# A change to a kernel

A Trainium2 kernel in raw Bass. Each change is traced through the code before it is run; then its result is given, and at the end why.

## The inputs

From the reference program:

~~~python
D_MODEL = 1024
BATCH = 1
SEQ = 128
DEPTH = 2
DEC_BATCH = 1
DEC_SEQ = 1024
PAST_LEN = 128
GRID_W = 64
EPS = 1e-6
CHUNK = 64
Q_BLOCK = 128
MLA_HEADS = 4
Q_LORA = 256
KV_LORA = 128
NOPE_DIM = 64
ROPE_DIM = 32
MLA_V_DIM = 64
ROPE_BASE = 10000.0
MLA_SCALE = (NOPE_DIM + ROPE_DIM) ** -0.5
GLA_HEADS = 4
GLA_DK = 64
GLA_DV = 64
GLA_GATE_RANK = 16
GLA_TAU = 16.0
GDN_HEADS = 8
GDN_DK = 64
GDN_DV = 64
CONV_W = 3
N_EXPERTS = 16
EXPERT_FF = 1024
EC_CAPACITY = 2
MLA_W = MLA_HEADS * MLA_V_DIM
GLA_QK = GLA_HEADS * GLA_DK
GLA_W = GLA_HEADS * GLA_DV
GDN_QK = GDN_HEADS * GDN_DK
GDN_W = GDN_HEADS * GDN_DV
MIX_W = MLA_W + GLA_W + GDN_W
IN_SIZES = (Q_LORA, KV_LORA, ROPE_DIM,
            GLA_QK, GLA_QK, GLA_W, 2 * GLA_GATE_RANK, GLA_W,
            GDN_QK, GDN_QK, GDN_W, GDN_W, 2 * GDN_HEADS, 2 * GDN_HEADS)
IN_DIM = sum(IN_SIZES)
kernel_name = 'hybrid_mla_gla_gdn_ec_flow_step'
~~~

The reference program's inputs, by name, type and shape:

~~~text
x_prompt: float32 [1, 128, 1024]
x_sample: float32 [1, 1024, 1024]
cache_ckv: float32 [1, 2, 128, 128]
cache_krope: float32 [1, 2, 128, 32]
state_gla: float32 [1, 2, 2, 4, 64, 64]
state_gdn: float32 [1, 2, 2, 8, 64, 64]
c: float32 [1, 1024]
c_ctx: float32 [1024]
w_in: float32 [2, 1024, 3552]
mla_q_norm: float32 [2, 256]
mla_wq_b: float32 [2, 256, 384]
mla_kv_norm: float32 [2, 128]
mla_wkv_b: float32 [2, 128, 512]
gla_wg: float32 [2, 2, 16, 256]
gla_bg: float32 [2, 2, 256]
gla_out_norm: float32 [2, 64]
gdn_conv: float32 [2, 3, 1536]
gdn_a_log: float32 [2, 2, 8]
gdn_dt_bias: float32 [2, 2, 8]
gdn_out_norm: float32 [2, 64]
w_out: float32 [2, 1024, 1024]
w_mod: float32 [2, 1024, 6144]
b_mod: float32 [2, 6144]
sandwich_norms: float32 [2, 4, 1024]
w_router: float32 [2, 1024, 16]
w_e1: float32 [2, 16, 1024, 1024]
w_e3: float32 [2, 16, 1024, 1024]
w_e2: float32 [2, 16, 1024, 1024]
~~~

## The kernel

This version passes the check below. Parts that the changes do not touch are left out, as marked.

~~~python
from contextlib import ExitStack, contextmanager
import numpy as np
import concourse.bass as bass
from concourse import mybir
F32 = mybir.dt.float32
I32 = mybir.dt.int32
U32 = mybir.dt.uint32
ALU = mybir.AluOpType
ACT = mybir.ActivationFunctionType
AX = mybir.AxisListType
P = 128
D = 1024
KD = D // P
# ... lines 14 to 17 left out
ROWS = SEQ + DEC
TILES = ROWS // P
EPS = 1e-6
GRID_W = 64
H_MLA, NOPE, ROPE, VD = 4, 64, 32, 64
QL, KVL = 256, 128
# ... lines 24 to 26 left out
H_GLA, GK = 4, 64
# ... lines 28 to 30 left out
GQ = H_GLA * GK
DQ = H_GDN * GK
IN_DIM = 3552
C_QLAT, C_KVLAT, C_KROPE = 0, 256, 384
C_GQ, C_GK, C_GV, C_GLR, C_GZ = 416, 672, 928, 1184, 1216
C_DQ, C_DK, C_DV, C_DZ, C_DB, C_DA = 1472, 1984, 2496, 3008, 3520, 3536
E_N = 16
# ... lines 38 to 41 left out
CAP = CAP_S + CAP_P
# ... lines 43 to 53 left out
    def restart(self):
        self.count = 0
# ... lines 56 to 58 left out
    def sb(self, name, shape, dt=F32):
        return self.ctx.enter_context(self.nc.sbuf_tensor(f"{self.name}_{name}", shape, dt))
    def ps(self, name, shape, dt=F32):
        return self.ctx.enter_context(self.nc.psum_tensor(f"{self.name}_{name}", shape, dt))
    def sem(self, name):
        s = self.ctx.enter_context(self.nc.semaphore(f"{self.name}_{name}"))
        self.sems.append(s)
        if not name.endswith("_steps"):
            self.shared(len(self.sems)).sem_inc(s, 1)
        return s
# ... lines 69 to 76 left out
        st = Stage(nc, name, ctx)
# ... lines 78 to 91 left out
        loaded, zeroed, stored = st.sem("loaded"), st.sem("zeroed"), st.sem("stored")
        with st.block() as block:
            @block.vector
            def _(dve):
                dve.memset(B.zero[:], 0.0).then_inc(zeroed, 1)
                dve.memset(B.ones[:], 1.0).then_inc(zeroed, 1)
                dve.memset(B.eps[:], EPS).then_inc(zeroed, 1)
# ... lines 99 to 111 left out
COLS = [[(C_KVLAT, 160), (C_GLR, 32), (C_DB, 32)], [(C_DQ, 512)], [(C_DK, 512)], [(C_DV, 512)], [(C_GQ, 512)],
        [(C_GV, 256), (C_GZ, 256)], [(C_DZ, 512)], [(C_QLAT, 256)]]
WIDE = 4 * 512
def proj_row(t):
    return 1 if isinstance(t, int) and t == 0 else t * P + 2
# ... lines 117 to 125 left out
def front(nc, T, B, l):
# ... lines 127 to 129 left out
    GB, GL = 2 * H_GDN, 2 * GQ
# ... lines 131 to 140 left out
    with stage(nc, "front") as st:
# ... lines 142 to 147 left out
        row, bias = st.sb("row", [P, 512]), st.sb("bias", [P, 512])
        colT, gainT = st.sb("colT", [P, 2, 4, KD]), st.sb("gainT", [P, 2, KD])
        ss = st.sb("ss", [P, TILES])
# ... lines 151 to 154 left out
        wkv, bg, gain = st.sb("wkv", [P, 512]), st.sb("bg", [P, GL]), st.sb("gain", [P, KVL])
# ... lines 156 to 159 left out
        gates, alog, dt = st.sb("gates", [P, TILES, 2 * GB]), st.sb("alog", [P, GB]), st.sb("dt", [P, GB])
        eb, ab = st.sb("eb", [P, 2, TILES, GB]), st.sb("ab", [P, TILES, GB])
        acc, macc = st.ps("acc", [P, 2, 512]), st.ps("macc", [P, 512])
        tr = st.ps("tr", [P, 5, 512])
# ... lines 164 to 167 left out
        xhat = flat(keysT)[:, 0:3 * D].rearrange("p (s d) -> p s d", s=3)
        sq = flat(values)[:, 0:2 * D].rearrange("p (s d) -> p s d", s=2)
        ksq = flat(values)[:, 0:TILES * KVL].rearrange("p (t c) -> p t c", t=TILES)
        turned = tr[:, 0:4, :].rearrange("p (s b) (k c) -> p s (b k) c", s=2, c=P)
# ... lines 172 to 180 left out
        w_in, w_used = ([st.sem(f"{x}{s}") for s in range(2)] for x in ("w_in", "w_used"))
        mw_in, mw_used = [st.sem(f"mw_in{s}") for s in range(4)], st.sem("mw_used")
        stored, t_in, y_out = [st.sem(f"stored{i}") for i in range(3)], [st.sem(f"t_in{i}") for i in range(2)], [st.sem(f"y_out{i}") for i in range(2)]
        wc_in, la_out, side_out = [st.sem(f"wc_in{i}") for i in range(2)], [st.sem(f"la_out{i}") for i in range(2)], st.sem("side_out")
        exp_done, silu_done, mod_done, row_done, rs_done, xhat_done, tr_done, xm_done, prod_done, evicted = (st.sem(x) for x in (
            "exp_done", "silu_done", "mod_done", "row_done", "rs_done", "xhat_done", "tr_done", "xm_done", "prod_done", "evicted"))
# ... lines 187 to 192 left out
        asem, dsem, psem = st.sem("act_steps"), st.sem("dve_steps"), st.sem("pool_steps")
        with st.block() as block:
            @block.sync
            def _(sp):
# ... lines 197 to 251 left out
                def store_conv(i):
# ... lines 253 to 257 left out
                    dst = T["qkv"][3 * g * P:(3 * g + 3) * P, p * 512:(p + 1) * 512].rearrange("(t p) c -> p t c", p=P)
# ... lines 259 to 327 left out
            def _(pe):
                def turn(t):
                    pe.wait_ge(xhat_done, t + 2)
                    if t >= 2:
                        pe.wait_ge(xm_done, KD * (t - 1) + 1)
                    for k in range(KD):
                        mm = pe.transpose(turned[:, t % 2, k, :], xhat[:, t % 3, k * P:(k + 1) * P], B.ident)
                    mm.then_inc(tr_done, 1)
# ... lines 336 to 350 left out
                def unit(n, t):
                    U = n * TILES + t
                    size = sum(c for _, c in COLS[n])
# ... lines 354 to 396 left out
                turn(0)
                turn(1)
# ... lines 399 to 401 left out
                for t in range(TILES):
                    unit(0, t)
                    if t + 2 < TILES:
                        turn(t + 2)
# ... lines 406 to 412 left out
            @block.gpsimd
            def _(pool):
                own, step = psem, Steps()
                def conv(i):
# ... lines 417 to 420 left out
                    pool.wait_ge(t_in[s], taps_ready(i))
# ... lines 422 to 424 left out
                    pool.tensor_tensor(x[:, 0], x[:, 0], x[:, 2], ALU.add).then_inc(mixed, 1)
                for i in range(9):
                    conv(i)
            @block.scalar
            def _(act):
                own, step = asem, Steps()
                win = T["w_in"][l].rearrange("(k p) n -> p k n", p=P)
                def evict(n, t):
                    U = n * TILES + t
                    size = sum(c for _, c in COLS[n])
                    act.wait_ge(prod_done, U + 2)
                    if n == 0:
                        act.activation(c0[:, t, :], acc[:, U % 2, 0:size], ACT.Copy).then_inc(evicted, 1)
                    else:
                        v = U - TILES
# ... lines 440 to 446 stand in the diff
                            act.dma_start(T["proj"][r:r + P, at:at + k], out[:, b, c:c + k]).then_inc(stored[b], 16)
                            c += k
                    if t == TILES - 1 and n + 2 < len(COLS):
                        c = 0
                        for at, k in COLS[n + 2]:
                            act.dma_start(w[:, n % 2, :, c:c + k], win[:, :, at:at + k]).then_inc(w_in[n % 2], 16)
                            c += k
                act.wait_ge(cond_in, 33)
                act.activation(e[:], cond[:], ACT.Exp, scale=-1.0).then_inc(exp_done, 1)
                for t in range(TILES):
                    if t >= 2:
                        act.wait_ge(own, t - 1)
                    act.activation(sq[:, t % 2], B.x[:, t, :], ACT.Square, accum_out=ss[:, t:t + 1]).then_inc(own, step())
                act.wait_ge(own, step.n)
                act.activation(ss[:], ss[:], ACT.Ln, bias=B.eps[:, 0:1], scale=1.0 / D).then_inc(own, step())
                act.wait_ge(own, step.n)
                act.activation(ss[:], ss[:], ACT.Exp, scale=-0.5).then_inc(rs_done, 1)
                act.wait_ge(const_in, 16 * 8 + 1)
                act.activation(alog[:], alog[:], ACT.Exp).then_inc(own, step())
                for t in range(TILES):
                    evict(0, t)
                    act.wait_ge(evicted, t + 2)
                    act.activation(ksq[:, t, :], kin[:, t, :], ACT.Square, accum_out=krs[:, t:t + 1]).then_inc(own, step())
                act.wait_ge(own, step.n)
                act.activation(krs[:], krs[:], ACT.Ln, bias=B.eps[:, 0:1], scale=1.0 / KVL).then_inc(own, step())
                act.wait_ge(own, step.n)
                act.activation(krs[:], krs[:], ACT.Exp, scale=-0.5).then_inc(krs_done, 1)
                act.activation(eb[:, 0], ba[:, :, 0:GB], ACT.Exp, scale=-1.0).then_inc(e_done, 1)
                act.wait_ge(ba_done, 2)
                act.activation(eb[:, 1], ab[:], ACT.Exp, scale=-1.0).then_inc(e_done, 1)
                act.wait_ge(e_done, 3)
                act.activation(eb[:, 1], eb[:, 1], ACT.Ln, bias=B.ones[:, 0:1]).then_inc(ln_done, 1)
                def la_logs(t):
                    act.wait_ge(logit_v, t + 2)
                    act.activation(absl[:], absl[:], ACT.Exp, scale=-1.0).then_inc(own, step())
                    act.wait_ge(own, step.n)
                    act.activation(absl[:], absl[:], ACT.Ln, bias=B.ones[:, 0:1]).then_inc(labs_a, 1)
                def conv_silu(i):
                    x = taps[:, i % 2]
                    act.wait_ge(conv_done, i + 2)
                    if i >= 6:
                        act.activation(x[:, 1], x[:, 1], ACT.Silu).then_inc(sq_done, 1)
# ... lines 489 to 510 left out
            def _(dve):
# ... lines 512 to 519 left out
                def normalise(t):
                    if t == 0:
                        dve.wait_ge(rs_done, 2)
                    if t >= 3:
                        dve.wait_ge(tr_done, t - 3 + 2)
                    dve.tensor_scalar(xhat[:, t % 3], B.x[:, t, :], ss[:, t:t + 1], None, ALU.mult).then_inc(xhat_done, 1)
                def modulate(t):
                    c = 0 if t == 0 else 1
                    dve.wait_ge(tr_done, t + 2)
                    for k in range(KD):
                        dve.tensor_scalar(xmT[:, k, t * P:(t + 1) * P], turned[:, t % 2, k, :], B.scale[:, c, 0, k:k + 1],
                                          B.shift[:, c, 0, k:k + 1], ALU.mult, ALU.add).then_inc(xm_done, 1)
# ... lines 532 to 563 left out
                scaled = krs[:].unsqueeze(2).to_broadcast([P, TILES, KVL])
# ... lines 565 to 635 left out
                def head_norms(i):
                    x = taps[:, i % 2]
                    dve.wait_ge(sq_done, i + 2)
                    dve.tensor_reduce(hss[:], x[:, 0].rearrange("p t (h e) -> p (t h) e", e=GK), AX.X, ALU.add).then_inc(hss_done, 1)
                    dve.wait_ge(hrs_done, i + 2)
                    if i < 3:
                        dve.tensor_scalar(hss[:], hss[:], float(GK) ** -0.5, None, ALU.mult).then_inc(own, step())
                        dve.wait_ge(own, step.n)
                    y = x[:, 1].rearrange("p t (h e) -> p (t h) e", e=GK)
                    dve.tensor_tensor(y, y, hss[:].unsqueeze(2).to_broadcast([P, 3 * H_GDN, GK]), ALU.mult).then_inc(y_done, 1)
# ... lines 646 to 651 left out
CH = 64
GROUPS = 5
KEYS_W = 10 * P
def scan(nc, T, B, l):
    H, G, PR = H_GDN, H_GLA, H_GDN // 2
# ... lines 657 to 665 left out
    turn = {}
# ... lines 667 to 676 left out
    with stage(nc, "scan") as st:
# ... lines 678 to 691 left out
        RD = st.sb("RD", [P, 2, 4, 2, PR])
        eg = st.sb("eg", [P, 2, 3, 32])
        S = st.sb("S", [P, 2, 2, PR, GK])
# ... lines 695 to 703 left out
        pA, pR, ring = st.ps("pA", [P, 4, 512]), st.ps("pR", [P, 2, 512]), st.ps("ring", [P, 2, 512])
# ... lines 705 to 718 left out
        gainT, ss = st.sb("gainT", [P, 2]), st.sb("ss", [P, TILES])
        mx, top, den, rden = (st.sb(x, [P, 2]) for x in ("mx", "top", "den", "rden"))
# ... lines 721 to 724 left out
        asem = st.sem("act_steps")
        dec = qk[:, :, 0:DQ]
        ident, cumB, strB, m64, dsel = B.ident, B.masks[:, 2, :], B.masks[:, 3, :], B.half_mask, B.dsel
        qk_in, gl_in, s_in = (st.sem(x) for x in ("qk_in", "gl_in", "s_in"))
        gate_in, v_in = ([st.sem(f"{x}{i}") for i in range(2)] for x in ("gate_in", "v_in"))
# ... lines 730 to 735 left out
        RD_v, P_v, TT_v, VN_v, t1_v, s_v, o_v, gq_v, gA_v, sg_v = (st.sem(x) for x in (
            "RD_v", "P_v", "TT_v", "VN_v", "t1_v", "s_v", "o_v", "gq_v", "gA_v", "sg_v"))
# ... lines 738 to 741 left out
        dsem = st.sem("dve_steps")
# ... lines 743 to 745 left out
        before, after = [quad(0), quad(3)], [quad(1), quad(2)]
# ... lines 747 to 750 left out
        with st.block() as block:
# ... lines 752 to 1200 left out
                def turned(g, i, which, made, done):
                    act.wait_ge(made, halves[g][i] + 2)
                    act.activation(kq[:, which, 8 * i:8 * i + 8, :].rearrange("p j c -> p (j c)"), two_banks(i), ACT.Copy).then_inc(done, 1)
# ... lines 1204 to 1417 left out
            def _(dve):
                own, step = dsem, Steps()
                def state_gates(g):
                    dve.wait_ge(gate_in[g % 2], 64 * (g // 2) + 65)
                    for d in range(2):
                        src = la[half(d), g % 2, 0:chunks[g] * H].rearrange("p (m r a) -> p a m r", r=PR, a=2)
                        for a in range(2):
                            ins = dve.tensor_copy(RD[half(d), a, 0:chunks[g], d, :], src[:, a])
# ... lines 1426 to 1624 left out
                        attend(at + 12)
                        gla_state(h, 0)
                        gla_state(h, 1)
                    block_out(g)
                    if g:
                        attend(at + 13)
                        attend(at + 14)
                    settle()
def mixer_output(nc, T, B, l):
    W3 = 768
    NH = W3 // GK
    with stage(nc, "mixer") as st:
        wout = st.sb("wout", [P, KD, D])
# ... lines 1638 to 1695 stand in the diff
                sp.dma_start(ygain[:], T["sandwich_norms"][l, 1].partition_broadcast(P)).then_inc(gate_in, 16)
# ... lines 1697 to 1887 stand in the diff
    PER_BANK = 512 // CAP
    with stage(nc, "ffn") as st:
        w1, w3, w2 = (st.sb(x, [P, RING, KD, P]) for x in ("w1", "w3", "w2"))
        xe, xp = st.sb("xe", [P, D]), st.sb("xp", [CAP_P, D])
        g_idx, s_idx = st.sb("g_idx", [P, 2], I32), st.sb("s_idx", [P, 2], I32)
        xT = st.sb("xT", [P, 2, KD, CAP])
        en = st.sb("en", [P, 2, CAP])
        hT = st.sb("hT", [P, 2, CAP])
        yT = st.sb("yT", [P, KD, CAP])
        ye, yp = st.sb("ye", [P, D]), st.sb("yp", [CAP_P, D])
        row = st.sb("row", [P, ROWS])
        junk = st.sb("junk", [P, DEC])
        counts = st.sb("counts", [P, TILES, 3])
# ... lines 1901 to 1904 left out
        token, gate = st.sb("token", [P, 2, E_N + 2]), st.sb("gate", [P, 2, E_N + 2])
        acc, hb = st.ps("acc", [P, 3, 512]), st.ps("hb", [P, 2, 512])
        tr, trp = st.ps("tr", [P, D]), st.ps("trp", [P, 512])
        slot_s, slot_p = trp[:, 0:2], trp[0:CAP_P, 2:4]
        w_in = [st.sem(f"w_in{i}") for i in range(RING)]
        w_used = [st.sem(f"w_used{i}") for i in range(RING)]
        idx_done, turned, xT_done, h_prod, silu_done, h_done, yT_done = (
            st.sem(x) for x in ("idx_done", "turned", "xT_done", "h_prod", "silu_done", "h_done", "yT_done"))
# ... lines 1913 to 1915 left out
        zeroed, cleared, dsem = st.sem("zeroed"), st.sem("cleared"), st.sem("dve_steps")
        gathered, scattered = B.gathered, B.scattered
        part = lambda c: acc[:, c // PER_BANK, (c % PER_BANK) * CAP:(c % PER_BANK + 1) * CAP]
        def turns(eng, body):
            body(0, 0, True)
            body(1, 1, False)
            with eng.Fori(1, E_N // 2) as i:
                for s in range(2):
                    body(i * 2 + s, s, False)
        with st.block() as block:
            @block.sync
            def _(sp):
                for e in range(2):
                    sp.wait_ge(ranked, e + 1)
                    sp.dma_start(row[:], T["affT"][e:e + 1, :].to_broadcast([P, ROWS])).then_inc(row_in, 16)
                def body(e, s, first):
                    for j in range(KF):
                        r = j % RING
                        c = slice(j * P, (j + 1) * P)
                        sp.wait_ge(w_used[r], e * PER + j // RING + 1)
                        sp.dma_start(w1[:, r], T["w_e1"][l, bass.ds(e, 1), :, c].rearrange("a (k p) n -> p (a k) n", p=P)).then_inc(w_in[r], 16)
                        sp.dma_start(w3[:, r], T["w_e3"][l, bass.ds(e, 1), :, c].rearrange("a (k p) n -> p (a k) n", p=P)).then_inc(w_in[r], 16)
                        sp.dma_start(w2[:, r].rearrange("p k n -> p (k n)"), T["w_e2"][l, bass.ds(e, 1), c, :].rearrange("a p n -> p (a n)")).then_inc(w_in[r], 16)
                        if j == 1:
                            sp.wait_ge(ranked, e + 3)
                            sp.dma_start(row[:], T["affT"][bass.ds(e + 2, 1), :].to_broadcast([P, ROWS])).then_inc(row_in, 16)
# ... lines 1942 to 1944 left out
            def _(pool):
# ... lines 1946 to 1961 left out
                def body(e, s, first):
                    pool.wait_ge(turned, e + 2)
                    pool.wait_ge(idx_done, e + 3)
                    pool.sem_inc(passed, 1)
                    gather()
                    if not first:
                        scatter(e - 1)
# ... lines 1969 to 1972 left out
            def _(pe):
                def turn_x(e):
                    pe.wait_ge(gathered, l * ((E_N + 1) * 32) + (e * 32 + 32))
                    for k in range(KD):
                        pe.transpose(tr[:, k * P:(k + 1) * P], xe[:, k * P:(k + 1) * P], B.ident)
                    for k in range(KD):
                        mm = pe.transpose(trp[:, k * CAP_P:(k + 1) * CAP_P], xp[:, k * P:(k + 1) * P], B.ident[0:CAP_P, 0:CAP_P])
                    mm.then_inc(turned, 1)
# ... lines 1981 to 1998 left out
                def body(e, s, first):
# ... lines 2000 to 2038 left out
            def _(act):
# ... lines 2040 to 2042 left out
                def body(e, s, first):
# ... lines 2044 to 2049 left out
                    for b in (1, 2):
                        n = min(PER_BANK, KD - b * PER_BANK)
                        ins = act.activation(yT[:, b * PER_BANK:b * PER_BANK + n, :].rearrange("p k n -> p (k n)"), acc[:, b, 0:n * CAP], ACT.Copy)
# ... lines 2053 to 2055 left out
            def _(dve):
# ... lines 2057 to 2093 left out
                def modulate(e, s):
                    dve.wait_ge(turned, e + 2)
                    for k in range(KD):
                        dve.tensor_scalar(xT[:, s, k, 0:CAP_S], tr[:, k * P:(k + 1) * P], B.scale[:, 1, 1, k:k + 1], B.shift[:, 1, 1, k:k + 1], ALU.mult, ALU.add).then_inc(own, step())
                    tp = trp[:, 0:KD * CAP_P].rearrange("p (k n) -> p k n", n=CAP_P)
                    sc, sh = (a[:, 0, 1, :].unsqueeze(2).to_broadcast([P, KD, CAP_P]) for a in (B.scale, B.shift))
                    dve.tensor_tensor(xT[:, s, :, CAP_S:], tp, sc, ALU.mult).then_inc(own, step())
                    dve.wait_ge(own, step.n)
                    dve.tensor_tensor(xT[:, s, :, CAP_S:], xT[:, s, :, CAP_S:], sh, ALU.add).then_inc(xT_done, 1)
# ... lines 2103 to 2121 left out
                def body(e, s, first):
# ... lines 2123 to 2154 left out
def expert_residual(nc, T, B, l):
    G = 3
    with stage(nc, "resid") as st:
        y = st.sb("y", [P, TILES, D])
        sq = st.sb("sq", [P, G, D])
        rs = st.sb("rs", [P, TILES])
        gate, ygain = st.sb("gate", [P, 2, D]), st.sb("ygain", [P, D])
        gate_in = st.sem("gate_in")
        y_in, rs_done = [st.sem(f"y_in{g}") for g in range(TILES // G)], st.sem("rs_done")
        asem, dsem = st.sem("act_steps"), st.sem("dve_steps")
        with st.block() as block:
            @block.sync
            def _(sp):
                for c in range(2):
                    sp.dma_start(gate[:, c, :], T["mod"][c, 5 * D:6 * D].partition_broadcast(P)).then_inc(gate_in, 16)
                sp.dma_start(ygain[:], T["sandwich_norms"][l, 3].partition_broadcast(P)).then_inc(gate_in, 16)
                for t in range(TILES):
                    sp.dma_start(y[:, t], T["moe"][t * P:(t + 1) * P, :]).then_inc(y_in[t // G], 16)
            @block.scalar
            def _(act):
                own, step = asem, Steps()
                for g in range(TILES // G):
                    r = rs[:, g * G:(g + 1) * G]
                    act.wait_ge(y_in[g], 16 * G + 1)
                    for j in range(G):
                        act.activation(sq[:, j], y[:, g * G + j], ACT.Square, accum_out=rs[:, g * G + j:g * G + j + 1]).then_inc(own, step())
                    act.wait_ge(own, step.n)
                    act.activation(r, r, ACT.Ln, bias=B.eps[:, 0:1], scale=1.0 / D).then_inc(own, step())
                    act.wait_ge(own, step.n)
                    act.activation(r, r, ACT.Exp, scale=-0.5).then_inc(rs_done, 1)
# ... lines 2185 to 2199 left out
        stored = st.sem("stored")
        with st.block() as block:
            @block.sync
            def _(sp):
                sp.dma_start(T["y_prompt"][0], B.x[:, 0, :]).then_inc(stored, 16)
                sp.dma_start(T["y_sample"][0].rearrange("(t p) d -> p t d", p=P), B.x[:, 1:TILES, :]).then_inc(stored, 16)
                sp.wait_ge(stored, 33)
# ... lines 2207 to 2217 left out
    row, col = (t // GRID_W).astype(np.float32), (t % GRID_W).astype(np.float32)
# ... lines 2219 to 2234 left out
def build(nc, T, last_stage=99):
    with ExitStack() as ctx:
        B = Buffers()
        sb = lambda n, s: ctx.enter_context(nc.sbuf_tensor(n, s, F32))
        B.gathered = ctx.enter_context(nc.semaphore("gathered"))
        B.scattered = ctx.enter_context(nc.semaphore("scattered"))
        B.x = sb("x_res", [P, TILES, D])
        B.masks = sb("masks_sb", [P, 4, P])
        B.ident = B.masks[:, 0, :]
        B.rope = sb("rope_sb", [P, TILES, 2, ROPE // 2])
        B.ids = sb("ids_sb", [P, TILES + P + 2 + CH])
        B.dsel = B.ids[:, TILES + P:TILES + P + 2]
        B.half_mask = B.ids[:, TILES + P + 2:]
        B.zero = sb("zero", [P, 32])
        B.ones = sb("ones", [P, P])
        B.eps = sb("eps", [P, 1])
        B.scale = sb("scale", [P, 2, 2, KD])
        B.shift = sb("shift", [P, 2, 2, KD])
        B.aff = sb("aff", [P, TILES, E_N + 2])
# ... lines 2254 to 2270 left out
    arrays, T = {}, {}
    for name, a in {**inputs, **host_constants()}.items():
        arrays[f"in_{name}"] = np.ascontiguousarray(a)
        T[name] = nc.dram_tensor(f"in_{name}", arrays[f"in_{name}"].shape, F32, kind="ExternalInput").ap()
    for name, shape in OUTS:
        T[name] = nc.dram_tensor(f"out_{name}", shape, F32, kind="ExternalOutput").ap()
    for name, shape in SCRATCH:
        T[name] = nc.dram_tensor(f"scratch_{name}", shape, F32, kind="Internal").ap()
# ... lines 2279 to 2281 left out
~~~

## The check

Each version is built for the chip and then run in the instruction-level simulator with its race detector on. The run must end, and the outputs must be finite and agree with the reference within bounds. A version can fail by a data race, a semaphore race, a deadlock, NaN or inf, wrong values, a read of memory that it has not written, or a refusal by the build. The simulator fills memory that was never written with NaN and refuses most reads of bytes that still belong to an earlier tile.

## Change 1, to the kernel above

~~~diff
--- before.py
+++ after.py
@@ -440,7 +440,13 @@
                         b = v % 3
                         if v >= 3:
                             act.wait_ge(stored[b], stored_by(v - 3))
-                        act.activation(out[:, b, 0:size], acc[:, U % 2, 0:size], ACT.Copy).then_inc(evicted, 1)
+                        gates = {C_GZ: 256, C_DZ: 0}.get(COLS[n][-1][0], size)
+                        if 0 < gates < size:
+                            act.activation(out[:, b, 0:gates], acc[:, U % 2, 0:gates], ACT.Copy)
+                        if gates < size:
+                            act.activation(out[:, b, gates:size], acc[:, U % 2, gates:size], ACT.Silu).then_inc(evicted, 1)
+                        else:
+                            act.activation(out[:, b, 0:size], acc[:, U % 2, 0:size], ACT.Copy).then_inc(evicted, 1)
                         act.wait_ge(evicted, U + 2)
                         r, c = proj_row(t), 0
                         for at, k in COLS[n]:
@@ -1638,58 +1644,48 @@
         wr = st.sb("wr", [P, KD, E_N])
         gain = st.sb("gain", [P, 2, GK])
         gate, ygain = st.sb("gate", [P, 2, D]), st.sb("ygain", [P, D])
-        o = st.sb("o", [P, D])
-        ob, z = st.sb("ob", [P, W3]), st.sb("z", [P, W3])
-        ss = st.sb("ss", [P, NH])
-        rs = st.sb("rs", [P, 2])
-        oT = st.sb("oT", [P, KD, P])
-        sq = st.sb("sq", [P, D])
+        o = st.sb("o", [P, 2, D])
+        ob, z = st.sb("ob", [P, 2, W3]), st.sb("z", [P, 2, W3])
+        ss = st.sb("ss", [P, 2, NH])
+        rs = st.sb("rs", [P, 2, 2])
+        oT, xT = st.sb("oT", [P, 2, KD, P]), st.sb("xT", [P, 2, KD, P])
+        sq = st.sb("sq", [P, 2, D])
         branch = st.sb("branch", [P, D])
         xhat = st.sb("xhat", [P, 2, D])
-        xT = st.sb("xT", [P, KD, P])
-        mx, den = st.sb("mx", [P, 1]), st.sb("den", [P, 1])
-        ex = st.sb("ex", [P, E_N])
-        af = st.sb("af", [P, E_N + 2])
+        mx, den = st.sb("mx", [P, 2]), st.sb("den", [P, 2])
+        ex = st.sb("ex", [P, 2, E_N])
+        af = st.sb("af", [P, 2, E_N + 2])
         affT = st.sb("affT", [E_N + 2, ROWS])
-        tr, acc, xtr = st.ps("tr", [P, KD, P]), st.ps("acc", [P, D]), st.ps("xtr", [P, KD, P])
+        acc, ring = st.ps("acc", [P, 2, D]), st.ps("ring", [P, 2, 4, P])
         lg, at = st.ps("lg", [P, 512]), st.ps("at", [P, 512])
-        w_in, t_in, zsilu_done, ss_done, rs_done, o_done, o_turned, oT_done, y_prod = (st.sem(x) for x in (
-            "w_in", "t_in", "zsilu_done", "ss_done", "rs_done", "o_done", "o_turned", "oT_done", "y_prod"))
-        yrs_done, branch_done, x_done, xrs_done, xhat_done, x_turned, xT_done, logits = (st.sem(x) for x in (
-            "yrs_done", "branch_done", "x_done", "xrs_done", "xhat_done", "x_turned", "xT_done", "logits"))
-        max_done, exp_done, aff_done, aff_turned, affT_done, all_stored = (st.sem(x) for x in (
-            "max_done", "exp_done", "aff_done", "aff_turned", "affT_done", "all_stored"))
-        stored = [st.sem("stored0"), st.sem("stored1")]
-        gate_in = st.sem("gate_in")
+        c_in, w_in, r_in, gate_in = (st.sem(x) for x in ("c_in", "w_in", "r_in", "gate_in"))
+        t_in, stored = ([st.sem(f"{x}{i}") for i in range(2)] for x in ("t_in", "stored"))
         x_in = [st.sem(f"x_in{g}") for g in range(3)]
-        asem, dsem = st.sem("act_steps"), st.sem("dve_steps")
-        def turns(eng, body):
-            body(0, 0)
-            body(1, 1)
-            with eng.Fori(1, (TILES - 3) // 2) as i:
-                for s in range(2):
-                    body(i * 2 + s, s)
-            for t in range(TILES - 3, TILES + 2):
-                body(t, t % 2)
-        def has(t, n=0):
-            return not isinstance(t, int) or 0 <= t + n < TILES
+        heads_v, heads_p, o_v, o_p, oT_a, y_p, y_a, y_r, acc_v, x_v, x_a, x_r = (st.sem(x) for x in (
+            "heads_v", "heads_p", "o_v", "o_p", "oT_a", "y_p", "y_a", "y_r", "acc_v", "x_v", "x_a", "x_r"))
+        xhat_v, x_p, xT_v, lg_p, mx_v, ex_a, af_v, at_p, at_v, all_stored = (st.sem(x) for x in (
+            "xhat_v", "x_p", "xT_v", "lg_p", "mx_v", "ex_a", "af_v", "at_p", "at_v", "all_stored"))
+        dsem, psem = st.sem("dve_steps"), st.sem("pool_steps")
+        power = st.sb("power", [P, NH])
+        def has(t):
+            return 0 <= t < TILES
         with st.block() as block:
             @block.sync
             def _(sp):
-                for dst, src in ((wout[:], T["w_out"][l].rearrange("(k p) n -> p k n", p=P)),
-                                 (wr[:], T["w_router"][l].rearrange("(k p) n -> p k n", p=P)),
-                                 (gain[:, 0, :], T["gla_out_norm"][l].partition_broadcast(P)),
-                                 (gain[:, 1, :], T["gdn_out_norm"][l].partition_broadcast(P))):
-                    sp.dma_start(dst, src).then_inc(w_in, 16)
                 def load(t):
-                    row = t * P if isinstance(t, int) else sp.snap(t * P)
-                    prow = proj_row(t) if isinstance(t, int) else sp.snap(t * P + 2)
-                    R, Q = bass.ds(row, P), bass.ds(prow, P)
-                    sp.wait_ge(o_turned, t + 1)
-                    for dst, src in ((o[:, 0:256], T["mla_out"][R, :]), (o[:, 256:], T["scan_f"][R, :]), (ob[:], T["scan_b"][R, :]),
-                                     (z[:, 0:GQ], T["proj"][Q, C_GZ:C_DQ]), (z[:, GQ:], T["proj"][Q, C_DZ:C_DB])):
-                        sp.dma_start(dst, src).then_inc(t_in, 16)
+                    s, r = t % 2, t * P
+                    q = proj_row(t)
+                    if t >= 2:
+                        sp.wait_ge(o_p, 2 * (t - 2) + 3)
+                    for dst, src in ((o[:, s, 0:256], T["mla_out"][r:r + P, :]), (o[:, s, 256:], T["scan_f"][r:r + P, :]), (ob[:, s], T["scan_b"][r:r + P, :]),
+                                     (z[:, s, 0:GQ], T["proj"][q:q + P, C_GZ:C_DQ]), (z[:, s, GQ:], T["proj"][q:q + P, C_DZ:C_DB])):
+                        sp.dma_start(dst, src).then_inc(t_in[s], 16)
                 load(0)
+                sp.dma_start(gain[:, 0, :], T["gla_out_norm"][l].partition_broadcast(P)).then_inc(c_in, 16)
+                sp.dma_start(gain[:, 1, :], T["gdn_out_norm"][l].partition_broadcast(P)).then_inc(c_in, 16)
+                wo = T["w_out"][l].rearrange("(k p) n -> p k n", p=P)
+                for k in range(0, KD, 2):
+                    sp.dma_start(wout[:, k:k + 2], wo[:, k:k + 2]).then_inc(w_in, 16)
                 load(1)
                 for c in range(2):
                     sp.dma_start(gate[:, c, :], T["mod"][c, 2 * D:3 * D].partition_broadcast(P)).then_inc(gate_in, 16)
@@ -1697,191 +1693,206 @@
                 xs = T["xs"].rearrange("(t p) d -> p t d", p=P)
                 for g in range(3):
                     sp.dma_start(B.x[:, 3 * g:3 * g + 3, :], xs[:, 3 * g:3 * g + 3, :]).then_inc(x_in[g], 16)
-                def body(t, s):
-                    if not has(t):
-                        return
-                    row = t * P if isinstance(t, int) else sp.snap(t * P)
-                    if has(t, 2):
-                        load(t + 2)
-                    sp.wait_ge(xhat_done, t + 2)
-                    sp.dma_start(T["xhat"][bass.ds(row, P), :], xhat[:, s]).then_inc(stored[s], 16)
-                turns(sp, body)
-                sp.wait_ge(affT_done, TILES + 1)
+                sp.dma_start(wr[:], T["w_router"][l].rearrange("(k p) n -> p k n", p=P)).then_inc(r_in, 16)
+                for t in range(-2, TILES):
+                    if t >= 0:
+                        sp.wait_ge(xhat_v, t + 2)
+                        sp.dma_start(T["xhat"][t * P:(t + 1) * P, :], xhat[:, t % 2]).then_inc(stored[t % 2], 16)
+                    if 2 <= t + 4 < TILES:
+                        load(t + 4)
+                sp.wait_ge(at_v, TILES + 1)
                 sp.dma_start(T["affT"], affT[:]).then_inc(all_stored, 16)
                 sp.wait_ge(all_stored, 17)
                 for s in range(2):
                     sp.wait_ge(stored[s], 16 * ((TILES + 1 - s) // 2) + 1)
+            @block.gpsimd
+            def _(pool):
+                own, step = psem, Steps()
+                pool.memset(power[:], -0.5).then_inc(own, step())
+                def head_scales(t):
+                    if has(t):
+                        pool.wait_ge(heads_v, t + 2)
+                        r = ss[:, t % 2]
+                        pool.tensor_scalar(r, r, GK * EPS, None, ALU.add).then_inc(own, step())
+                        pool.wait_ge(own, step.n)
+                        pool.tensor_tensor(r, r, power[:], ALU.pow).then_inc(heads_p, 1)
+                def row_scale(t, i, done, scaled):
+                    if has(t):
+                        pool.wait_ge(done, t + 2)
+                        r = rs[:, t % 2, i:i + 1]
+                        pool.tensor_scalar(r, r, D * EPS, None, ALU.add).then_inc(own, step())
+                        pool.wait_ge(own, step.n)
+                        pool.tensor_tensor(r, r, power[:, 0:1], ALU.pow).then_inc(scaled, 1)
+                for t in range(-3, TILES):
+                    row_scale(t, 0, y_a, y_r)
+                    row_scale(t, 1, x_a, x_r)
+                    head_scales(t + 3)
             @block.scalar
             def _(act):
-                own, step = asem, Steps()
-                def gates(t):
-                    act.wait_ge(t_in, t * 80 + 81)
-                    act.activation(z[:], z[:], ACT.Silu).then_inc(zsilu_done, 1)
-                def head_logs(t):
-                    act.wait_ge(ss_done, t + 2)
-                    act.activation(ss[:], ss[:], ACT.Ln, bias=B.eps[:, 0:1], scale=1.0 / GK).then_inc(own, step())
-                def head_scales():
-                    act.activation(ss[:], ss[:], ACT.Exp, scale=-0.5).then_inc(rs_done, 1)
-                def turned(t):
-                    act.wait_ge(o_turned, t + 2)
-                    act.wait_ge(y_prod, t + 1)
-                    act.activation(oT[:], tr[:], ACT.Copy).then_inc(oT_done, 1)
-                for t in range(2):
-                    gates(t)
-                    head_logs(t)
-                    act.wait_ge(own, step.n)
-                    head_scales()
-                    if t == 0:
-                        turned(0)
-                act.sem_clear(own)
-                step.restart()
-                def body(t, s):
+                for t in range(-3, TILES + 2):
+                    s = t % 2
                     if has(t):
-                        act.wait_ge(y_prod, t + 2)
-                        act.activation(sq[:], acc[:], ACT.Square, accum_out=rs[:, 0:1]).then_inc(own, step())
-                        act.wait_ge(own, step.n)
-                        act.activation(rs[:, 0:1], rs[:, 0:1], ACT.Ln, bias=B.eps[:, 0:1], scale=1.0 / D).then_inc(own, step())
-                        act.wait_ge(own, step.n)
-                        act.activation(rs[:, 0:1], rs[:, 0:1], ACT.Exp, scale=-0.5).then_inc(yrs_done, 1)
-                    if has(t, 1):
-                        turned(t + 1)
-                    if has(t, 2):
-                        gates(t + 2)
-                    if has(t):
-                        act.wait_ge(x_done, t + 2)
-                        act.activation(sq[:], B.x[:, t, :], ACT.Square, accum_out=rs[:, 1:2]).then_inc(own, step())
-                        act.wait_ge(own, step.n)
-                        act.activation(rs[:, 1:2], rs[:, 1:2], ACT.Ln, bias=B.eps[:, 0:1], scale=1.0 / D).then_inc(own, step())
-                        if has(t, 2):
-                            head_logs(t + 2)
-                        act.wait_ge(own, step.n)
-                        act.activation(rs[:, 1:2], rs[:, 1:2], ACT.Exp, scale=-0.5).then_inc(xrs_done, 1)
-                        if has(t, 2):
-                            head_scales()
-                    if has(t, -1):
-                        act.wait_ge(max_done, t + 1)
-                        act.activation(ex[:], lg[:, 0:E_N], ACT.Exp, bias=mx[:, 0:1], accum_out=den[:]).then_inc(exp_done, 1)
-                    if has(t):
-                        act.sem_clear(own)
-                        step.restart()
-                turns(act, body)
+                        act.wait_ge(y_p, t + 2)
+                        act.activation(sq[:, 0], acc[:, s], ACT.Square, accum_out=rs[:, s, 0:1]).then_inc(y_a, 1)
+                        act.wait_ge(x_v, t + 2)
+                        act.activation(sq[:, 1], B.x[:, t, :], ACT.Square, accum_out=rs[:, s, 1:2]).then_inc(x_a, 1)
+                    if has(t - 2):
+                        act.wait_ge(mx_v, t - 2 + 2)
+                        act.activation(ex[:, s], lg[:, 0:E_N], ACT.Exp, bias=mx[:, s:s + 1], accum_out=den[:, s:s + 1]).then_inc(ex_a, 1)
+                    if has(t + 3):
+                        if t + 3 >= 2:
+                            act.wait_ge(y_p, t + 1 + 2)
+                        for i in range(2):
+                            act.wait_ge(o_p, 2 * (t + 3) + i + 2)
+                            act.activation(oT[:, 1 - s, 4 * i:4 * i + 4], ring[:, i], ACT.Copy).then_inc(oT_a, 1)
             @block.tensor
             def _(pe):
-                pe.wait_ge(w_in, 65)
-                def turn(t):
-                    pe.wait_ge(o_done, t + 2)
-                    pe.wait_ge(oT_done, t + 1)
-                    for k in range(KD):
-                        mm = pe.transpose(tr[:, k, :], o[:, k * P:(k + 1) * P], B.ident)
-                    mm.then_inc(o_turned, 1)
+                def turn_o(t):
+                    pe.wait_ge(o_v, t + 2)
+                    for i in range(2):
+                        if t < 3:
+                            pe.wait_ge(oT_a, 2 * t + i - 1 if t else 1)
+                        else:
+                            pe.wait_ge(xT_v, 2 * (t - 3) + i + 2)
+                        for k in range(4):
+                            c = (4 * i + k) * P
+                            mm = pe.transpose(ring[:, i, k, :], o[:, t % 2, c:c + P], B.ident)
+                        mm.then_inc(o_p, 1)
+                def turn_x(t):
+                    pe.wait_ge(xhat_v, t + 2)
+                    for i in range(2):
+                        if t + 2 < TILES:
+                            pe.wait_ge(oT_a, 2 * (t + 2) + i + 2)
+                        else:
+                            pe.wait_ge(xT_v, 2 * (t - 1) + i + 2)
+                        for k in range(4):
+                            c = (4 * i + k) * P
+                            mm = pe.transpose(ring[:, i, k, :], xhat[:, t % 2, c:c + P], B.ident)
+                        mm.then_inc(x_p, 1)
                 def project(t):
-                    pe.wait_ge(oT_done, t + 2)
-                    pe.wait_ge(branch_done, t + 1)
+                    pe.wait_ge(oT_a, 2 * t + 3)
+                    if t == 0:
+                        pe.wait_ge(w_in, 65)
+                    if t >= 2:
+                        pe.wait_ge(acc_v, t)
                     for n in range(2):
                         for k in range(KD):
-                            mm = pe.matmul(acc[:, n * 512:(n + 1) * 512], oT[:, k, :], wout[:, k, n * 512:(n + 1) * 512], start=k == 0, stop=k == KD - 1)
-                    mm.then_inc(y_prod, 1)
-                turn(0)
-                project(0)
-                turn(1)
-                def body(t, s):
-                    if has(t, -1):
-                        pe.wait_ge(xhat_done, t + 1)
-                        for k in range(KD):
-                            mm = pe.transpose(xtr[:, k, :], xhat[:, 1 - s, k * P:(k + 1) * P], B.ident)
-                        mm.then_inc(x_turned, 1)
-                        pe.wait_ge(xT_done, t + 1)
-                        for k in range(KD):
-                            mm = pe.matmul(lg[:, 0:E_N], xT[:, k, :], wr[:, k, :], start=k == 0, stop=k == KD - 1)
-                        mm.then_inc(logits, 1)
-                    if has(t, 1):
+                            mm = pe.matmul(acc[:, t % 2, n * 512:(n + 1) * 512], oT[:, t % 2, k, :], wout[:, k, n * 512:(n + 1) * 512], start=k == 0, stop=k == KD - 1)
+                    mm.then_inc(y_p, 1)
+                def route(t):
+                    if t == 0:
+                        pe.wait_ge(r_in, 17)
+                    pe.wait_ge(xT_v, 2 * t + 3)
+                    pe.wait_ge(ex_a, t + 1)
+                    for k in range(KD):
+                        mm = pe.matmul(lg[:, 0:E_N], xT[:, t % 2, k, :], wr[:, k, :], start=k == 0, stop=k == KD - 1)
+                    mm.then_inc(lg_p, 1)
+                def turn_affinity(t):
+                    pe.wait_ge(af_v, t + 2)
+                    pe.wait_ge(at_v, t + 1)
+                    pe.transpose(at[0:E_N + 2, 0:P], af[:, t % 2], B.ident).then_inc(at_p, 1)
+                for t in range(-3, TILES + 3):
+                    if has(t + 1):
                         project(t + 1)
-                    if has(t, 2):
-                        turn(t + 2)
-                    if has(t, -1):
-                        pe.wait_ge(aff_done, t + 1)
-                        pe.wait_ge(affT_done, t)
-                        pe.transpose(at[0:E_N + 2, 0:P], af[:], B.ident).then_inc(aff_turned, 1)
-                turns(pe, body)
+                    if has(t):
+                        turn_x(t)
+                    if has(t - 1):
+                        route(t - 1)
+                    if has(t + 3):
+                        turn_o(t + 3)
+                    if has(t - 3):
+                        turn_affinity(t - 3)
             @block.vector
             def _(dve):
                 own, step = dsem, Steps()
                 dve.memset(af[:], 0.0).then_inc(own, step())
-                dve.wait_ge(w_in, 65)
                 def head_sums(t):
-                    m = o[:, 256:]
-                    dve.wait_ge(t_in, t * 80 + 81)
-                    dve.tensor_tensor(m, m, ob[:], ALU.add).then_inc(own, step())
-                    dve.wait_ge(own, step.n)
-                    dve.tensor_tensor(ob[:], m, m, ALU.mult).then_inc(own, step())
-                    dve.wait_ge(own, step.n)
-                    dve.tensor_reduce(ss[:], ob[:].rearrange("p (h e) -> p h e", e=GK), AX.X, ALU.add).then_inc(ss_done, 1)
+                    s = t % 2
+                    m = o[:, s, 256:]
+                    dve.wait_ge(t_in[s], 80 * (t // 2) + 81)
+                    dve.tensor_tensor(m, m, ob[:, s], ALU.add).then_inc(own, step())
+                    dve.wait_ge(own, step.n)
+                    dve.tensor_tensor(ob[:, s], m, m, ALU.mult).then_inc(own, step())
+                    dve.wait_ge(own, step.n)
+                    dve.tensor_reduce(ss[:, s], ob[:, s].rearrange("p (h e) -> p h e", e=GK), AX.X, ALU.add).then_inc(heads_v, 1)
+                    dve.tensor_tensor(m, m, z[:, s], ALU.mult).then_inc(own, step())
                 def head_norms(t):
-                    m = o[:, 256:]
-                    mh = m.rearrange("p (h e) -> p h e", e=GK)
-                    dve.wait_ge(zsilu_done, t + 2)
-                    dve.tensor_tensor(m, m, z[:], ALU.mult).then_inc(own, step())
+                    s = t % 2
+                    mh = o[:, s, 256:].rearrange("p (h e) -> p h e", e=GK)
                     dve.wait_ge(own, step.n)
                     dve.tensor_tensor(mh[:, 0:H_GLA], mh[:, 0:H_GLA], gain[:, 0:1, :].to_broadcast([P, H_GLA, GK]), ALU.mult).then_inc(own, step())
                     dve.tensor_tensor(mh[:, H_GLA:], mh[:, H_GLA:], gain[:, 1:2, :].to_broadcast([P, H_GDN, GK]), ALU.mult).then_inc(own, step())
                     dve.wait_ge(own, step.n)
-                    dve.wait_ge(rs_done, t + 2)
-                    dve.tensor_tensor(mh, mh, ss[:].unsqueeze(2).to_broadcast([P, NH, GK]), ALU.mult).then_inc(o_done, 1)
-                for t in range(2):
-                    head_sums(t)
-                    head_norms(t)
-                dve.wait_ge(gate_in, 49)
-                for c in range(2):
-                    dve.tensor_tensor(gate[:, c, :], gate[:, c, :], ygain[:], ALU.mult).then_inc(own, step())
-                for g in range(3):
-                    dve.wait_ge(x_in[g], 17)
-                dve.wait_ge(own, step.n)
-                dve.sem_clear(own)
-                step.restart()
-                def tile_scale(t):
-                    return 0 if isinstance(t, int) and t == 0 else 1
-                def body(t, s):
-                    if has(t, -2):
-                        dve.wait_ge(aff_turned, t)
-                        dve.tensor_copy(affT[:, bass.ds((t - 2) * P, P)], at[0:E_N + 2, 0:P]).then_inc(affT_done, 1)
-                    if has(t, -1):
-                        c = tile_scale(t - 1) if isinstance(t, int) else 1
-                        dve.wait_ge(x_turned, t + 1)
-                        for k in range(KD):
-                            dve.tensor_scalar(xT[:, k, :], xtr[:, k, :], B.scale[:, c, 1, k:k + 1], B.shift[:, c, 1, k:k + 1], ALU.mult, ALU.add).then_inc(own, step())
+                    dve.wait_ge(heads_p, t + 2)
+                    dve.tensor_tensor(mh, mh, ss[:, s].unsqueeze(2).to_broadcast([P, NH, GK]), ALU.mult).then_inc(o_v, 1)
+                def modulate(t):
+                    c = 0 if t == 0 else 1
+                    if t >= 2:
+                        dve.wait_ge(lg_p, t - 2 + 2)
+                    for i in range(2):
+                        dve.wait_ge(x_p, 2 * t + i + 2)
+                        for k in range(4 * i, 4 * i + 4):
+                            ins = dve.tensor_scalar(xT[:, t % 2, k, :], ring[:, i, k % 4, :], B.scale[:, c, 1, k:k + 1], B.shift[:, c, 1, k:k + 1], ALU.mult, ALU.add)
+                        ins.then_inc(xT_v, 1)
+                def residual(t):
+                    s = t % 2
+                    if t == 0:
+                        dve.wait_ge(gate_in, 49)
+                        for c in range(2):
+                            dve.scalar_tensor_tensor(gate[:, c, :], gate[:, c, :], float(D) ** 0.5, ygain[:], ALU.mult, ALU.mult).then_inc(own, step())
                         dve.wait_ge(own, step.n)
-                        dve.sem_inc(xT_done, 1)
+                    if t % 3 == 0:
+                        dve.wait_ge(x_in[t // 3], 17)
+                    dve.wait_ge(y_r, t + 2)
+                    if t:
+                        dve.wait_ge(x_v, t + 1)
+                    dve.scalar_tensor_tensor(branch[:], acc[:, s], rs[:, s, 0:1], gate[:, 1 if t else 0, :], ALU.mult, ALU.mult).then_inc(acc_v, 1)
+                    dve.wait_ge(acc_v, t + 2)
+                    dve.tensor_tensor(B.x[:, t, :], B.x[:, t, :], branch[:], ALU.add).then_inc(x_v, 1)
+                def normalise(t):
+                    s = t % 2
+                    dve.wait_ge(x_r, t + 2)
+                    if t >= 2:
+                        dve.wait_ge(stored[s], 16 * (t // 2) + 1)
+                        dve.wait_ge(x_p, 2 * (t - 2) + 3)
+                    dve.tensor_scalar(xhat[:, s], B.x[:, t, :], rs[:, s, 1:2], float(D) ** 0.5, ALU.mult, ALU.mult).then_inc(xhat_v, 1)
+                def largest(t):
+                    s = t % 2
+                    dve.wait_ge(lg_p, t + 2)
+                    dve.tensor_reduce(mx[:, s:s + 1], lg[:, 0:E_N], AX.X, ALU.max).then_inc(own, step())
+                    dve.wait_ge(own, step.n)
+                    dve.tensor_scalar(mx[:, s:s + 1], mx[:, s:s + 1], -1.0, None, ALU.mult).then_inc(mx_v, 1)
+                def affinity(t):
+                    s = t % 2
+                    dve.wait_ge(ex_a, t + 2)
+                    dve.reciprocal(den[:, s:s + 1], den[:, s:s + 1]).then_inc(own, step())
+                    if t >= 2:
+                        dve.wait_ge(at_p, t - 2 + 2)
+                    dve.wait_ge(own, step.n)
+                    dve.tensor_scalar(af[:, s, 0:E_N], ex[:, s], den[:, s:s + 1], None, ALU.mult).then_inc(af_v, 1)
+                    dve.wait_ge(af_v, t + 2)
+                    dve.tensor_copy(B.aff[:, t, :], af[:, s]).then_inc(own, step())
+                for t in range(-3, TILES + 4):
+                    if has(t - 1):
+                        modulate(t - 1)
                     if has(t):
-                        dve.wait_ge(yrs_done, t + 2)
-                        dve.scalar_tensor_tensor(branch[:], acc[:], rs[:, 0:1], gate[:, tile_scale(t), :], ALU.mult, ALU.mult).then_inc(branch_done, 1)
-                        dve.wait_ge(branch_done, t + 2)
-                        dve.tensor_tensor(B.x[:, t, :], B.x[:, t, :], branch[:], ALU.add).then_inc(x_done, 1)
-                    if has(t, 2):
-                        head_sums(t + 2)
-                    if has(t, -1):
-                        dve.wait_ge(logits, t + 1)
-                        dve.tensor_reduce(mx[:], lg[:, 0:E_N], AX.X, ALU.max).then_inc(own, step())
-                        dve.wait_ge(own, step.n)
-                        dve.tensor_scalar(mx[:], mx[:], -1.0, None, ALU.mult).then_inc(max_done, 1)
+                        residual(t)
+                    if t == -3:
+                        dve.wait_ge(c_in, 33)
+                        dve.tensor_scalar(gain[:], gain[:], float(GK) ** 0.5, None, ALU.mult).then_inc(own, step())
+                    if has(t + 3):
+                        head_sums(t + 3)
                     if has(t):
-                        dve.wait_ge(xrs_done, t + 2)
-                        dve.wait_ge(stored[s], (t // 2) * 16 + 1 if isinstance(t, int) else t * 8 + (1 - 8 * s))
-                        dve.tensor_scalar(xhat[:, s], B.x[:, t, :], rs[:, 1:2], None, ALU.mult).then_inc(xhat_done, 1)
-                    if has(t, 2):
-                        head_norms(t + 2)
-                    if has(t, -1):
-                        dve.wait_ge(exp_done, t + 1)
-                        dve.reciprocal(den[:], den[:]).then_inc(own, step())
-                        dve.wait_ge(own, step.n)
-                        dve.tensor_scalar(af[:, 0:E_N], ex[:], den[:, 0:1], None, ALU.mult).then_inc(own, step())
-                        dve.wait_ge(own, step.n)
-                        dve.sem_inc(aff_done, 1)
-                        dve.tensor_copy(B.aff[:, t - 1, :], af[:]).then_inc(own, step())
-                    if has(t, -1) or has(t, 2):
-                        dve.wait_ge(own, step.n)
-                        dve.sem_clear(own)
-                        step.restart()
-                turns(dve, body)
+                        normalise(t)
+                    if has(t + 3):
+                        head_norms(t + 3)
+                    if has(t - 2):
+                        largest(t - 2)
+                    if has(t - 2):
+                        affinity(t - 2)
+                    if has(t - 3):
+                        dve.wait_ge(at_p, t - 3 + 2)
+                        dve.tensor_copy(affT[:, (t - 3) * P:(t - 2) * P], at[0:E_N + 2, 0:P]).then_inc(at_v, 1)
 def experts(nc, T, B, l):
     RING = 4
     PER = KF // RING
~~~

### Trace

1. Hunks in order.
 - `evict`: Copy becomes Copy and/or Silu by column group; touches `out`, `acc`, `evicted`.
 - Mixer buffers: `o`, `ob`, `z`, `ss`, `rs`, `oT`, `xT`, `sq`, `mx`, `den`, `ex`, `af` are doubled. PSUM becomes `acc` [P,2,D], `ring` [P,2,4,P], `lg`, `at`. New semaphores and `power`.
 - SP: unrolled loads with `t_in[s]`, new `c_in`, `w_in`, `r_in`.
 - Pool: new block computing `pow` scales.
 - ACT: only squares, exp and the `oT` copies.
 - PE: `turn_o` and `turn_x` share `ring`.
 - DVE: rewritten with deeper pipelining.

2. Space. PSUM: `acc` holds 2·1024 fp32, 4 banks. `ring` holds 1024 fp32, 2 banks. `lg` and `at` take one each, so 8 in all, exactly the eight 2 KiB banks. SBUF growth is about 5,700 words, near 23 KB. The stage comes to about 108 KB, and the printed residents add about 44 KB, below 208 KiB.

3. `evict`. For n=5, `COLS[5][-1][0]` is C_GZ, so gates=256 and size=512: Copy on 0:256, Silu on 256:512 with the increment. For n=6 gates=0, so Silu covers all 512. Every other group has gates=size and takes the old Copy. Can the store run before the unmarked Copy ends? The Trainium skill gives ScalarE a strict FIFO queue, and the Silu behind the Copy carries `evicted`, so the wait at U+2 follows both. `z` then arrives with Silu applied, and the mixer's own Silu is gone.

4. Arithmetic. `(ss + GK*EPS)^-0.5` times `gain·sqrt(GK)` equals gain / sqrt(ss/GK + EPS). `rs` with D·EPS is matched by `sqrt(D)` in `gate` and in `normalise`. `ss` is reduced from `ob`=m·m before `m` is multiplied by `z`, as the norm needs. The values agree.

5. Pool operands are all SBUF. `power` is memset with step 1. The first `head_scales` waits for step 2, so the memset has also counted. Whether `ALU.pow` is accepted there is something the Trainium skill does not say.

6. Semaphore base. `sem()` increments every semaphore not ending in `_steps` by one, so after k increments the value is k+1. Loads: `t_in[s]` waits 80·(t//2)+81, matching five DMAs of 16. `load(2)` waits `o_p` ≥ 3, which is both halves of `turn_o(0)`, and that follows `head_sums(0)`. `w_in` 65 is four DMAs, `c_in` 33 two, `r_in` 17 one. Final `stored` waits are 81 for five even stores and 65 for four odd ones.

7. `acc`: `project(t)` waits `acc_v` ≥ t; after `residual(t-2)` the value is t. ACT's square of that slot precedes it through `y_a`, `y_r` and the branch instruction. `lg`: `route(t)` waits `ex_a` ≥ t+1, met after the exp of t-1. `at`: `at_v` ≥ t+1 is met after the copy of t-1. These close.

8. ACT scratch: does `sq[:, 0]` get rewritten too early? Between tiles ACT waits `x_v`, which DVE raises after `y_r`, which Pool raises after `y_a`. The same kind of chain covers `sq[:, 1]` through `x_r` and `normalise`. For `oT`, tile 2 waits `y_p` ≥ 2, which is `project(0)` finished.

9. `ring`, the new shared PSUM. PE's order of use is o0, o1, o2, x0, o3, x1 and so on. Each use of half i must follow the eviction of the preceding use of that half. For `turn_x(0)`: `oT_a` ≥ 2·2+i+2 = 6+i. Eviction of o2 half 0 is the fifth `oT_a` increment, value 6, so this is right. For `turn_o(3)`: `xT_v` ≥ 2+i, the eviction of x0 half i, also right. The tail, `turn_x(7)`: `xT_v` ≥ 14+i, x6 half i, right.

10. The first turns: `pe.wait_ge(oT_a, 2 * t + i - 1 if t else 1)`. The conditional takes the whole expression, so t=0 waits 1, which holds at once and is proper. For t=1 the waits are 1 (i=0) and 2 (i=1). Eviction of o0 half 0 takes `oT_a` from 1 to 2, and of half 1 to 3. So half 0 needs 2 and half 1 needs 3; both waits are one short. For t=2 they are 3 and 4 where o1's halves need 4 and 5.

11. Is the missing edge supplied elsewhere? Before `turn_o(1)` PE waits only `o_v` ≥ 3. That is DVE's `head_norms(1)`, which depends on `t_in[1]`, `c_in` and `heads_p`. Pool's `head_scales(1)` depends on `heads_v`. `load(1)` has no wait. ACT is in none of these chains, and PE's loop at t=-2 does nothing but `turn_o(1)`, since `project(0)` comes at t=-1. So PE's transposes into `ring[:, 0]` are not ordered after ACT's `act.activation(oT[:, 1 - s, 4 * i:4 * i + 4], ring[:, i], ACT.Copy)` for tile 0.

12. For t=2, `project(0)` first waits `oT_a` ≥ 3, only o0's evictions. `o_v` ≥ 4 goes through `load(2)`, which waits `o_p`, a PE count. Tile 1's copy of half 0 (value 4) is again not awaited. That is a write against a read of the same bank, and the Trainium skill warns that the hardware does not arbitrate a TensorE write against a ScalarE read there.

13. Deadlock, briefly. PE at t=0 needs `xhat_v` ≥ 2. DVE gets there through `residual(0)`, `head_sums(3)` (its load needs `o_p` ≥ 5, already made by `turn_o(1)`) and `normalise(0)`. `turn_o(3)` then needs `modulate(0)`, which DVE runs next on `x_p`. ACT's tile 3 copy follows. No cycle appears.

14. DVE read-after-write pairs wait on `own`, `acc_v`, `af_v` or `x_r`. Slots of `xhat`, `xT`, `mx`, `den` and `af` are guarded by `x_p`, `stored`, `lg_p`, `mx_v`, `ex_a` and `at_p` at the right counts.

15. Weighing. The only fault found is the off-by-one in `turn_o` for t=1 and t=2. DVE's long head work may let the copy finish first in time, so values could come out right, but no semaphore orders the accesses, and the race detector is on. The forecast is a data race on `ring`, first between PE's tile 1 transposes and ACT's copy of tile 0.

Verdict before the run: it fails with a data race (chance of passing: 5 in 100).

### Result

The version failed with a data race.

~~~text
PsumBankConflict: PSUM bank conflict (core 0): PE WRITE(mixer_ring) and the earlier Activation READ(mixer_ring) both use PSUM bank 4, partitions 0-31, and nothing orders them: the earlier instruction is Activation instruction #761 and engine PE is only synchronized with Activation instructions through #760.
Prior Instruction I-11191 : ACT Activation wait:S[mixer_o_p]>=2 out=[dt.float32@mixer_oT_set:[[2048, 128], [1, 512]]] in=[dt.float32@mixer_ring_set:[[1024, 128], [1, 512]], 0, 1, 0] func=ActivationFunctionType.Copy  update:S[mixer_oT_a]++1
Current Instruction I-11302 :  PE Matmult wait:S[mixer_oT_a]>=1 out=[dt.float32@mixer_ring_set:[[1024, 128], [1, 128]]] in=[dt.float32@masks_sb_set:[[512, 128], [1, 128]], dt.float32@mixer_o_set+1024:[[2048, 128], [1, 128]]] start_tensor_calc=True stop_tensor_calc=True is_transpose=True tile_size=(128, 128) tile_position=(0, 0) 
~~~

## Trying a fix

Steps 10 and 11 found the race: PE's wait `mixer_oT_a` >= 1 admits the first `turn_o(1)` transpose before ACT's #761, the half-0 copy of tile 0. The count must be `2 * t + i`, which also mends tile 2 (step 12).
Behind it stands a cycle that step 13 missed. At t=3 DVE ends its turn waiting for `at_p` >= 2, from `turn_affinity(0)`. PE places that after `turn_o(6)`, which waits for `xT_v` >= 8; `modulate(0)` to `modulate(2)` reach only 7. The eighth comes from `modulate(3)`, in DVE's next turn. Putting `turn_affinity` before `turn_o` breaks the cycle and leaves every count and the order of ring uses alone.

~~~diff
--- before.py
+++ after.py
@@ -1752,5 +1752,5 @@
                     for i in range(2):
                         if t < 3:
-                            pe.wait_ge(oT_a, 2 * t + i - 1 if t else 1)
+                            pe.wait_ge(oT_a, 2 * t + i if t else 1)
                         else:
                             pe.wait_ge(xT_v, 2 * (t - 3) + i + 2)
@@ -1799,8 +1799,8 @@
                     if has(t - 1):
                         route(t - 1)
+                    if has(t - 3):
+                        turn_affinity(t - 3)
                     if has(t + 3):
                         turn_o(t + 3)
-                    if has(t - 3):
-                        turn_affinity(t - 3)
             @block.vector
             def _(dve):
~~~

Tile 1 now waits for `oT_a` 2 and 3, tile 2 for 4 and 5: exactly the copies that free each half, and ACT makes them without needing the turn that waits. The moved `turn_affinity(t - 3)` needs `af_v` and `at_v` from DVE's turn t-1, so it adds no cycle. The remaining risk is an ordering fault further along the pipeline or a numerical bound, since the failed run stopped early in the mixer. Chance of passing: 88 in 100.

The patched version passed the check.

The run confirms that the two edits together pass; it was not on a chip. The count edit cures the race without extra order. No run tested the count edit without the move, so the deadlock rests on the recount. Nothing is given up: where both calls run, `turn_o(t + 3)` already waits for `modulate(t)`, after `affinity(t - 3)` in DVE's order. The `affT` copy could instead move behind `modulate` in DVE's next turn (not run).

## Why change 1 failed

The message names the conflict, and the Trainium skill on PSUM gives the rule: a TensorE write and a ScalarE read of one bank and quadrant are not arbitrated and raise an error. Before the change `tr` served only `o`, and `pe.wait_ge(oT_done, t + 1)` counted the whole earlier copy. Afterwards PE could overwrite tile 0 before the copy. A chip is exposed when the two overlap or PE's write comes first (not run).

The trace in hindsight. The forecast was right, by the true cause; steps 10 and 11 decided it, and step 12 holds for tile 2.

Step 13 is false: "No cycle appears". It ran only t=0, where `turn_affinity` and the `affT` copy do not yet run; the cycle closes at t=3. No run showed this deadlock, because the race stopped the first run and the patched version moves the call. Step 15's "The only fault found" left it out too.

Step 1 calls `w_in` new, but the mixer had a `w_in` before. Step 2's "about 44 KB" recounts to 10,606 printed words, 42.4 KB. Step 5's open `pow` doubt is settled for the build and simulator only.

To carry over. When a PSUM slot is reused, by one producer or several, write out the semaphore value after each eviction, starting base included, and compare it with every reuse wait, special first trips too. Then follow each engine's order through a steady-state trip for cycles, because the first trip skips the late stages.
